# A change to a kernel

A Trainium2 kernel in Tile. Each change is traced through the code before it is run; then its result is given, and at the end why.

## The inputs

From the reference program:

~~~python
D_MODEL = 1024
BATCH = 1
SEQ = 512
DEPTH = 1
DEC_BATCH = 1
DEC_SEQ = 1024
PAST_LEN = 128
MLA_HEADS = 8
QK_NOPE = 128
QK_ROPE = 64
QK_HEAD = QK_NOPE + QK_ROPE
V_HEAD = 128
Q_LORA = 384
KV_LORA = 256
MLA_WIDTH = MLA_HEADS * V_HEAD
ROPE_THETA = 10000.0
Q_BLOCK = 128
SSM_EXPAND = 2
SSM_INNER = SSM_EXPAND * D_MODEL
SSM_HEADDIM = 64
SSM_HEADS = SSM_INNER // SSM_HEADDIM
SSM_GROUPS = 4
SSM_STATE = 128
SSM_CONV_DIM = SSM_INNER + 2 * SSM_GROUPS * SSM_STATE
CONV_WIDTH = 5
CHUNK = 128
EPS = 1e-6
IN_SIZES = (Q_LORA, KV_LORA, QK_ROPE, MLA_WIDTH,
            SSM_INNER, SSM_CONV_DIM, SSM_HEADS, SSM_HEADS,
            D_MODEL, D_MODEL)
N_IN = Q_LORA + KV_LORA + QK_ROPE + MLA_WIDTH + SSM_INNER + SSM_CONV_DIM + 2 * SSM_HEADS + 2 * D_MODEL
kernel_name = 'hybrid_mla_ssd_gated_encoder'
~~~

The reference program's inputs, by name, type and shape:

~~~text
x_prompt: float32 [1, 512, 1024]
x_sample: float32 [1, 1024, 1024]
c_prompt: float32 [1, 1024]
c_sample: float32 [1, 1024]
norm_g: float32 [1, 1024]
w_ada: float32 [1, 1024, 3072]
b_ada: float32 [1, 3072]
w_in: float32 [1, 1024, 8960]
q_a_norm: float32 [1, 384]
w_q_up: float32 [1, 384, 1536]
kv_a_norm: float32 [1, 256]
w_kv_up: float32 [1, 256, 2048]
q_norm: float32 [1, 192]
k_norm: float32 [1, 192]
w_proj_a: float32 [1, 1024, 1024]
conv_w: float32 [1, 5, 3072]
conv_b: float32 [1, 3072]
dt_bias_f: float32 [1, 32]
dt_bias_b: float32 [1, 32]
a_log_f: float32 [1, 32]
a_log_b: float32 [1, 32]
d_f: float32 [1, 32]
d_b: float32 [1, 32]
ssm_norm: float32 [1, 2048]
w_proj_b: float32 [1, 2048, 1024]
w_out: float32 [1, 1024, 1024]
~~~

## The kernel

This version passes the check below. Parts that the changes do not touch are left out, as marked.

~~~python
from itertools import chain
import numpy as np
import concourse.bass as bass
import concourse.tile as tile
from concourse import bacc as _bacc, mybir
from concourse.bass_utils import run_bass_kernel_spmd
F32 = mybir.dt.float32
F32R = mybir.dt.float32r
U8 = mybir.dt.uint8
AF = mybir.ActivationFunctionType
ALU = mybir.AluOpType
AX = mybir.AxisListType
PSUM = bass.MemoryType.PSUM
DRAM = bass.MemoryType.DRAM
P = 128
T = 1536
W = 512
NW = 3
DM = 1024
KD = 8
H = 8
NOPE = 128
ROPE = 64
QH = 192
G = 4
E = 8
HH = 2
PPB = 10
RP = 0
RM0, RM1 = 0.45, 0.45
LAG = 1
SBB = 2
GI = 2
STG = 3
KRB = 2
ASC = 0.85
PHB = 3
VLAG = 2
ABB = 4
HLEAD = 2
SLAG = 0
XPB = 1
T1B = 1
TMPB = 1
STB = 1
MODV = ["ABABABAB"] * 3
NV = (0, 1)
LXQ = "s"
ORDER = "a0 l0 n0 l1 m00 a1 n1 w l2 m01 m10 b00 b10 m11 n2 b01 b11 m20 m21 b02 b12"
POOLSUB = ()
HEAD = 0
PEND = 0
NSTEP = 1
NY = 1
cuts = (1, 7, 14, 21, 28)
EBB = 2
WV = "SAV"
SB0 = 1
XDP = (0, 0, 0, 0, 0)
COFF = 3
DOFF = 3
# ... lines 62 to 64 left out
KSB = 2
GTB = 1
NCH = 12
EPS = 1e-6
SEQS = ((0, 512), (512, 1024))
COLS = {}
_off = 0
for _n, _c in (("norm_g", 8), ("b_ada", 24), ("q_a", 3), ("kv_a", 2), ("conv_b", 24), ("conv_w", 120),
               ("ssm_norm", 16), ("d_f", 16), ("d_b", 16), ("qn", 1), ("kn", 1)):
    COLS[_n] = (_off, _c)
    _off += _c
NCOLS = _off
BLK_KRDT = 5
BLK_GATE = 6
BLK_Z = 14
BLK_XS = 30
BLK_B = 46
BLK_C = 50
BLK_GA = 54
BLK_GB = 62
NBLK = 70
def _body(nc, tc, A, O):
    V, S, GP, PE = nc.vector, nc.scalar, nc.gpsimd, nc.tensor
    pools = []
    def pool(name, bufs=1, space=None, side="left"):
        cm = tc.tile_pool(name=name, bufs=bufs, side=side) if space is None else tc.tile_pool(name=name, bufs=bufs, space=space)
        p = cm.__enter__()
        pools.append((name, cm))
        return p
    def close(*names):
        for name in names:
            i = max(i for i, (n, _) in enumerate(pools) if n == name)
            pools.pop(i)[1].__exit__(None, None, None)
    def r32(ap):
        return ap.bitcast(F32)
    def sub(out, a, b):
        V.tensor_tensor(out, a, b, op=ALU.subtract)
    def mm3(out, ah, al, bh, bl, first, last):
        PE.matmul(out, lhsT=ah, rhs=bh, start=first, stop=False)
        PE.matmul(out, lhsT=ah, rhs=bl, start=False, stop=False)
        PE.matmul(out, lhsT=al, rhs=bh, start=False, stop=last)
    def rstd(out, ss, n):
        S.activation(out, ss, AF.Ln, bias=epsc, scale=1.0 / n)
        S.activation(out, out, AF.Exp, scale=-0.5)
    const = pool("const")
    dram = pool("dram", space=DRAM)
    cols = const.tile([P, NCOLS], F32, name="cols")
    nc.sync.dma_start(out=cols, in_=A["cols"])
    rows = const.tile([P, 256], F32, name="rows")
    nc.sync.dma_start(out=rows, in_=A["rows"].partition_broadcast(P))
    cmat = const.tile([P, 5, P], F32, name="cmat")
    nc.sync.dma_start(out=cmat, in_=A["cmat"])
    maskb = const.tile([P, P], U8, name="maskb")
    ident, triF, triB, selL, selF = (cmat[:, i, :] for i in range(5))
    V.tensor_scalar(maskb, triF, -1.0, 1.0, op0=ALU.mult, op1=ALU.add)
    ones = const.tile([P, P], F32, name="ones")
    V.memset(ones, 1.0)
    epsc = const.tile([P, 1], F32, name="epsc")
    V.memset(epsc, EPS)
    half = const.tile([P, 8], F32, name="half")
    V.memset(half, -0.5)
    neg = const.tile([P, 8], F32, name="neg")
    V.memset(neg, -1.0)
    def col(name, i=0, n=1):
        o = COLS[name][0] + i
        return cols[:, o:o + n]
    cT = const.tile([P, KD, 2], F32, name="cT")
    nc.sync.dma_start(out=cT, in_=A["cT"])
    sc = const.tile([P, KD, 2], F32, name="sc")
    V.tensor_scalar(cT, cT, 0.5, None, op0=ALU.mult)
    S.activation(sc, cT, AF.Tanh)
    V.scalar_tensor_tensor(sc, sc, 1.0, cT, op0=ALU.add, op1=ALU.mult)
    cwh = const.tile([P, 144], F32, name="cwh")
    V.tensor_scalar(cwh, cols[:, COLS["conv_b"][0]:COLS["conv_b"][0] + 144], 0.5, None, op0=ALU.mult)
    dsum = const.tile([P, 16], F32, name="dsum")
    V.tensor_tensor(dsum, col("d_f", 0, 16), col("d_b", 0, 16), op=ALU.add)
    gqk = const.tile([P, 1], F32, name="gqk")
    V.tensor_tensor(gqk, col("qn"), col("kn"), op=ALU.mult)
    mod = const.tile([P, 2, KD, 2], F32, name="mod")
    gate = const.tile([P, KD, 2], F32, name="gate")
    qcT = [[dram.tile([P, W], F32, name=f"qcT{i}_{w}") for w in range(NW)] for i in range(5)]
    qnT = [[dram.tile([P, W], F32, name=f"qnT{i}_{w}") for w in range(NW)] for i in range(5)]
    krD = dram.tile([P, NCH, ROPE], F32, name="krD")
    sgA = [[dram.tile([P, W], F32, name=f"sgA{i}_{w}") for w in range(NW)] for i in range(8)]
    tga = [[dram.tile([P, W], F32, name=f"tga{i}_{w}") for w in range(NW)] for i in range(8)]
    tgb = [[dram.tile([P, W], F32, name=f"tgb{i}_{w}") for w in range(NW)] for i in range(8)]
    rsD = [[dram.tile([W], F32, name=f"rsD{i}_{w}") for w in range(NW)] for i in range(8)]
    aT = [[dram.tile([P, W], F32, name=f"aT{i}_{w}") for w in range(NW)] for i in range(8)]
    yT = [[dram.tile([P, W], F32, name=f"yT{i}_{w}") for w in range(NW)] for i in range(16)]
    arD = [dram.tile([64, P], F32, name=f"arD{c}") for c in range(NCH)]
    dtD = dram.tile([P, 4, 2, G, NCH * E], F32, name="dtD")
    xbD = [[dram.tile([P, W + P], F32, name=f"xbD{g}_{c}") for c in range(NCH)] for g in range(G)]
    sbD = [[dram.tile([P, W], F32, name=f"sbD{g}_{c}") for c in range(NCH)] for g in range(G)]
    scH = const.tile([P, KD, 2], F32R, name="scH")
    scL = const.tile([P, KD, 2], F32R, name="scL")
    V.tensor_copy(scH, sc)
    sub(scL, sc, r32(scH))
    hp = pool("hT")
    hH = [hp.tile([P, KD, W], F32R, name=f"hH{w}") for w in range(NW)]
    hL = [hp.tile([P, KD, W], F32R, name=f"hL{w}") for w in range(NW)]
    wp = pool("wp")
    mmp = pool("mmp", bufs=3, space=PSUM)
    smp = pool("smp", bufs=3, space=PSUM)
    pre0 = pool("pre")
    kd = pre0.tile([P, T], F32, name="kd", bufs=1)
    p0 = pool("p0")
    xts = []
    def load_x(w):
        xt = p0.tile([P, KD, W], F32, name="xt", bufs=3)
        for q in range(2):
            dict(s=nc.sync, a=nc.scalar, g=nc.gpsimd)[LXQ].dma_start(out=xt[:, 4 * q:4 * q + 4, :], in_=A["xT"][w, :, 4 * q:4 * q + 4, :])
        xts.append(xt)
    def norm_x(w):
        xt = xts[w]
        ss = p0.tile([P, W], F32, name="ss", bufs=2)
        eng = V if w in NV else GP
        for k in range(KD):
            if k == 0:
                S.activation(ss, xt[:, k, :], AF.Square)
            else:
                sq = p0.tile([P, W], F32, name="sq", bufs=3)
                S.activation(sq, xt[:, k, :], AF.Square)
                eng.tensor_tensor(ss, ss, sq, op=ALU.add)
        ps = smp.tile([P, W], F32, name="sm")
        PE.matmul(ps, lhsT=ones, rhs=ss, start=True, stop=True)
        rs = p0.tile([P, W], F32, name="rs", bufs=1)
        rstd(rs, ps, DM)
        V.tensor_tensor(xt, xt, rs.unsqueeze(1).broadcast_to([P, KD, W]), op=ALU.mult)
    def ada(hf):
        pss = [mmp.tile([2, W], F32, name="mm") for _ in range(2)]
        for k in range(KD):
            for j in range(2):
                o = (8 * j + 4 * hf) * P
                wa = p0.tile([P, W], F32, name="wa", bufs=8)
                nc.sync.dma_start(out=wa, in_=A["w_ada"][k, :, o:o + W])
                PE.matmul(pss[j], lhsT=sc[:, k, :], rhs=wa, start=k == 0, stop=k == KD - 1)
        pt = smp.tile([P, 2, 4, 2], F32, name="sm")
        for j in range(2):
            row = p0.tile([P, W], F32, name="row", bufs=1)
            S.copy(row[:2], pss[j])
            for m in range(4):
                PE.transpose(out=pt[:, j, m, :], in_=row[:2, m * P:(m + 1) * P], identity=ident[:2, :2])
        kk = slice(4 * hf, 4 * hf + 4)
        b4 = lambda name, i: col(name, i + 4 * hf, 4).unsqueeze(2).broadcast_to([P, 4, 2])
        V.tensor_tensor(mod[:, 1, kk], pt[:, 1], b4("b_ada", 8), op=ALU.add)
        V.scalar_tensor_tensor(mod[:, 1, kk], mod[:, 1, kk], 1.0, b4("norm_g", 0), op0=ALU.add, op1=ALU.mult)
        V.tensor_tensor(mod[:, 0, kk], pt[:, 0], b4("b_ada", 0), op=ALU.add)
    def modulate(w, hf):
        xt = xts[w]
        s = 0 if w == 0 else 1
        for k in range(4 * hf, 4 * hf + 4):
            if MODV[w][k] == "A":
                S.activation(xt[:, k, :], xt[:, k, :], AF.Identity, bias=mod[:, 0, k, s:s + 1], scale=mod[:, 1, k, s:s + 1])
                V.tensor_copy(hH[w][:, k, :], xt[:, k, :])
            else:
                V.tensor_scalar(xt[:, k, :], xt[:, k, :], mod[:, 1, k, s:s + 1], mod[:, 0, k, s:s + 1], op0=ALU.mult, op1=ALU.add)
                S.copy(hH[w][:, k, :], xt[:, k, :])
            (GP if (w, k) in POOLSUB else V).tensor_tensor(hL[w][:, k, :], xt[:, k, :], r32(hH[w][:, k, :]), op=ALU.subtract)
    def wsplit(src):
        ws = wp.tile([P, 4, P], F32, name="ws", bufs=2)
        nc.sync.dma_start(out=ws, in_=src)
        a = wp.tile([P, 4, P], F32R, name="wh", bufs=3)
        b = wp.tile([P, 4, P], F32R, name="wl", bufs=3)
        S.copy(a, ws)
        sub(b, ws, r32(a))
        return a, b
    wA = wB = None
    def ahead():
        nonlocal wA, wB
        wA = list(zip(*(wsplit(A["w_in"][BLK_KRDT, hf]) for hf in range(2))))
        wB = []
        for hf in range(2):
            ws = wp.tile([P, 4, P], F32, name="ws", bufs=2)
            nc.sync.dma_start(out=ws, in_=A["w_in"][0, hf])
            a, b = (p0.tile([P, W], F32, name="wa", bufs=8).bitcast(F32R).rearrange("p (k c) -> p k c", k=4) for _ in range(2))
            S.copy(a, ws)
            sub(b, ws, r32(a))
            wB.append((a, b))
        wB = list(zip(*wB))
    def begin(q, w):
        wh, wl = (wA, wB)[q]
        ps = mmp.tile([P, W], F32, name="mm")
        for k in range(KD):
            mm3(ps, wh[k // 4][:, k % 4, :], wl[k // 4][:, k % 4, :], hH[w][:, k, :], hL[w][:, k, :], k == 0, k == KD - 1)
        if q == 0:
            S.copy(kd[:, w * W:(w + 1) * W], ps)
        else:
            t = pre0.tile([P, W], F32, name="ft", bufs=2)
            S.copy(t, ps)
            nc.sync.dma_start(out=qcT[0][w], in_=t)
    for op in ORDER.split():
        dict(l=load_x, n=norm_x, a=ada, m=modulate, w=ahead, b=begin)[op[0]](*map(int, op[1:]))
    close("p0")
    yp = pool("yp", bufs=2, space=PSUM)
    p1 = pool("p1")
    pS = pool("pb", side="right")
    def wblock(blk):
        return zip(*(wsplit(A["w_in"][blk, hf]) for hf in range(2)))
    def gate_ada(q):
        ps = smp.tile([2, W], F32, name="sm")
        for k in range(KD):
            wa = p1.tile([P, W], F32, name="raw0", bufs=1)
            nc.sync.dma_start(out=wa, in_=A["w_ada"][k, :, 16 * P + q * W:16 * P + (q + 1) * W])
            hl = p1.tile([P, 2 * W], F32, name="raw1", bufs=1).bitcast(F32R)
            ah, al = hl[:, :W], hl[:, W:]
            S.copy(ah, wa)
            sub(al, wa, r32(ah))
            mm3(ps, scH[:, k, :], scL[:, k, :], ah, al, k == 0, k == KD - 1)
            yield
        row = tmp("ft")
        S.copy(row[:2], ps)
        pt = smp.tile([P, 4, 2], F32, name="sm")
        for m in range(4):
            PE.transpose(out=pt[:, m, :], in_=row[:2, m * P:(m + 1) * P], identity=ident[:2, :2])
        gt = gate[:, 4 * q:4 * q + 4, :]
        V.tensor_tensor(gt, pt, col("b_ada", 16 + 4 * q, 4).unsqueeze(2).broadcast_to([P, 4, 2]), op=ALU.add)
        V.tensor_scalar(gt, gt, 0.5, None, op0=ALU.mult)
    def inproj_steps(blk, evac):
        wh, wl = wblock(blk)
        for w in range(NW):
            ps = mmp.tile([P, W], F32, name="mm")
            for k in range(KD):
                mm3(ps, wh[k // 4][:, k % 4, :], wl[k // 4][:, k % 4, :], hH[w][:, k, :], hL[w][:, k, :], k == 0, k == KD - 1)
            evac(w, ps)
            yield
    def inproj(blk, evac):
        for _ in inproj_steps(blk, evac):
            pass
    def tmp(name="tmp"):
        return dict(tmp=pS, ft=pre0).get(name, p1).tile([P, W], F32, name=name, bufs=TMPB if name == "tmp" else 2)
    free = [kd]
    def chtile():
        return free.pop() if free else p1.tile([P, T], F32, name="ch", bufs=5)
    def rms_cols(tiles, gains, ss, n, w, dst):
        ws_ = slice(w * W, (w + 1) * W)
        ps = smp.tile([P, W], F32, name="sm")
        PE.matmul(ps, lhsT=ones, rhs=ss, start=True, stop=True)
        rs = tmp("zt")
        rstd(rs, ps, n)
        for t, g, d in zip(tiles, gains, dst):
            V.scalar_tensor_tensor(t[:, ws_], t[:, ws_], g, rs, op0=ALU.mult, op1=ALU.mult)
            nc.sync.dma_start(out=d[w], in_=t[:, ws_])
    def norm_qc():
        def squares(w, js):
            f = lambda: pS.tile([P, 2, HH, P], F32, name="ab", bufs=ABB).rearrange("p d h l -> p (d h l)")
            if len(js) == 2:
                ss, sq, ts = f(), f(), [f(), f()]
            else:
                ss = p1.tile([P, 2 * W], F32, name="raw1", bufs=1)
                ss, sq = ss[:, :W], ss[:, W:]
                ts = [tmp("ft"), tmp("ft"), p1.tile([P, W], F32, name="raw0", bufs=1)]
            for i, j in enumerate(js):
                nc.sync.dma_start(out=ts[i], in_=qcT[j][w])
                if i == 0:
                    S.activation(ss, ts[i], AF.Square)
                else:
                    S.activation(sq, ts[i], AF.Square)
                    V.tensor_tensor(ss, ss, sq, op=ALU.add)
            return ss, ts
        def scaled(w, js, ss, ts):
            ps = smp.tile([P, W], F32, name="sm")
            PE.matmul(ps, lhsT=ones, rhs=ss, start=True, stop=True)
            rstd(ss, ps, len(js) * P)
            for i, j in enumerate(js):
                V.scalar_tensor_tensor(ts[i], ts[i], col("kv_a" if len(js) == 2 else "q_a", i), ss, op0=ALU.mult, op1=ALU.mult)
                nc.sync.dma_start(out=qnT[j][w], in_=ts[i])
        last = None
        for item in [(w, js) for w in range(NW) for js in ((3, 4), (0, 1, 2))]:
            now = (*item, *squares(*item))
            yield
            if last:
                scaled(*last)
                yield
            last = now
        scaled(*last)
    def evsplit(hi, lo, src):
        S.copy(hi, src)
        sub(lo, src, r32(hi))
    def early():
        nonlocal p2c, qtab, krr, skr, wk0
        p2c = pool("p2c", side="right")
        qtab = p2c.tile([P, 8, 4, 32], F32, name="qtab")
        krr = p2c.tile([P, NCH, ROPE], F32, name="krr")
        skr = p2c.tile([P, NCH], F32, name="skr")
# ... lines 349 to 352 left out
        for tab, ro in ((ktab, 192), (qtab, 128)):
            for j, (tr, g0) in enumerate(((0, 0), (0, 32), (1, 32), (1, 0))):
                V.scalar_tensor_tensor(tab[:, :, j, :], rope[:, :, tr, :], -1.0 if j == 2 else 1.0,
                                       rows[:, ro + g0:ro + g0 + 32].unsqueeze(1).broadcast_to([P, 8, 32]), op0=ALU.mult, op1=ALU.mult)
        kr = cb[:, 0:768].rearrange("p (b r) -> p b r", b=NCH)
        nc.sync.dma_start(out=kr, in_=krD)
        krt = cb[:, 768:1536].rearrange("p (b r) -> p b r", b=NCH)
        kra = p1.tile([P, 2 * W], F32, name="raw1", bufs=1)[:, 0:768].rearrange("p (b r) -> p b r", b=NCH)
        S.activation(krt, kr, AF.Square)
        V.tensor_reduce(skr, krt, axis=AX.X, op=ALU.add)
        for (o, n) in SEQS:
            b0, nb = o // P, n // P
            bb = slice(b0, b0 + nb)
            V.tensor_tensor(kra[:, bb, :], kr[:, bb, :], ktab[:, :nb, 0:2, :].rearrange("p b t r -> p b (t r)"), op=ALU.mult)
            V.tensor_tensor(krt[:, bb, 0:32], kr[:, bb, 32:64], ktab[:, :nb, 2, :], op=ALU.mult)
            V.tensor_tensor(krt[:, bb, 32:64], kr[:, bb, 0:32], ktab[:, :nb, 3, :], op=ALU.mult)
        V.tensor_tensor(krr, kra, krt, op=ALU.add)
        load_qc(0, 0)
        wk0 = kv_weights(p2c, 0)
    QC = {}
    def loadsplit(pl, srcs, w):
        n = 6 if pl is p3 else 1
        hi = pl.tile([P, 4, W], F32R, name="hi", bufs=n)
        lo = pl.tile([P, 4, W], F32R, name="lo", bufs=n)
        for j in range(4):
            sg = pl.tile([P, W], F32, name="sg", bufs=4 if pl is p3 else 2)
            nc.sync.dma_start(out=sg, in_=srcs[j][w])
            evsplit(hi[:, j, :], lo[:, j, :], sg)
        return hi, lo
    def wq(src):
        ws = p3w.tile([P, 4, P], F32, name="ws", bufs=2)
        nc.sync.dma_start(out=ws, in_=src)
        a = p3w.tile([P, 4, P], F32R, name="wh", bufs=3)
        b = p3w.tile([P, 4, P], F32R, name="wl", bufs=3)
        evsplit(a, b, ws)
        return a, b
    def stage(src, n=W):
        sg = p2c.tile([P, W], F32, name="stg", bufs=STG)
        nc.sync.dma_start(out=sg[:, :n], in_=src)
        return sg[:, :n]
    def kv_weights(pl, hd):
        wkh = pl.tile([P, 2, 256], F32R, name="wkh", bufs=1 if pl is p2c else 2)
        wkl = pl.tile([P, 2, 256], F32R, name="wkl", bufs=1 if pl is p2c else 2)
        for k in range(2):
            evsplit(wkh[:, k, :], wkl[:, k, :], stage(A["w_kv"][hd, k], 256))
        return wkh, wkl
    def load_qc(si, w):
        o, n = SEQS[si]
        pq = p2c if (si, w) != (1, 0) else p2
        qh = pq.tile([P, 5, W], F32R, name="qh", bufs=1)
        ql = pq.tile([P, 5, W], F32R, name="ql", bufs=1)
        for j in (3, 4, 0, 1, 2):
            evsplit(qh[:, j, :], ql[:, j, :], stage(qnT[j][o // W + w]))
        QC[si, w] = (qh, ql)
    p2c = qtab = krr = skr = p2 = spp = wk0 = p3 = p3w = None
    NDT = 2 * G * NCH * E
    ND = G * NCH * E
# ... lines 410 to 417 left out
    for q in range(3):
        ps = smp.tile([P, 4, P], F32, name="sm")
        for i in range(4):
            c = q * 4 + i
            PE.transpose(out=ps[:, i, :], in_=kd[:, c * P:(c + 1) * P], identity=ident)
        S.copy(kr[:, q * 4:(q + 1) * 4, :], ps[:, :, 0:ROPE])
        for d in range(2):
            V.tensor_tensor(dtr[:, d, :, q * 4:(q + 1) * 4, :],
                            ps[:, :, 64 + 32 * d:96 + 32 * d].rearrange("p c (g e) -> p g c e", g=G),
                            rows[:, 32 * d:32 * d + 32].rearrange("p (g e) -> p g e", g=G).unsqueeze(2).broadcast_to([P, G, 4, E]),
                            op=ALU.add)
    nc.sync.dma_start(out=krD, in_=kr)
    x = fl(dtr)
    u = s0[:, NDT:]
    V.scalar_tensor_tensor(u, x, -1.0, x, op0=ALU.mult, op1=ALU.max)
    S.activation(u, u, AF.Exp, scale=-1.0)
    zz = s1[:, :NDT]
    V.tensor_scalar(zz, u, 2.0, None, op0=ALU.add)
    V.reciprocal(zz, zz)
    V.tensor_tensor(zz, zz, u, op=ALU.mult)
    z2 = u
    V.tensor_tensor(z2, zz, zz, op=ALU.mult)
# ... lines 440 to 443 left out
    V.scalar_tensor_tensor(pq, pq, 1.0, zz, op0=ALU.add, op1=ALU.mult)
    V.tensor_scalar(x, x, 0.0, None, op0=ALU.max)
    dt = fl(dta[0])
    V.scalar_tensor_tensor(dt, pq, 2.0, x, op0=ALU.mult, op1=ALU.add)
    ea = pS.tile([P, 2, P], F32, name="cu", bufs=2)[:, 0, 0:64]
# ... lines 449 to 455 left out
    for d, (tri, sel) in enumerate(((triF, selL), (triB, selF))):
        ps = smp.tile([P, ND], F32, name="sm")
        PE.matmul(ps, lhsT=tri, rhs=a[:, d].rearrange("p g c e -> p (g c e)"), start=True, stop=True)
        ac = dta[1][:, d].rearrange("p g c e -> p (g c e)")
        S.copy(ac, ps)
        pl = smp.tile([P, ND], F32, name="sm")
        PE.matmul(pl, lhsT=sel, rhs=ac, start=True, stop=True)
        dc = dta[2][:, d].rearrange("p g c e -> p (g c e)")
        V.tensor_tensor(dc, pl, ac, op=ALU.subtract)
        V.tensor_scalar(dc, dc, 0.0, None, op0=ALU.min)
# ... lines 466 to 474 left out
    for c in range(NCH):
        ps = smp.tile([64, P], F32, name="sm")
        PE.transpose(out=ps, in_=act[:, c, :], identity=ident)
        ar = pS.tile([P, 2, P], F32, name="cu", bufs=2)[0:64, 0]
# ... lines 479 to 482 left out
            def ev(w, ps):
                t = tmp("ft")
                S.copy(t, ps)
                nc.sync.dma_start(out=qcT[i][w], in_=t)
            return inproj_steps(i, ev)
        elif kind == "gate":
            def ev(w, ps):
                t = tmp("ft")
                S.activation(t, ps, AF.Tanh, scale=0.5)
                V.scalar_tensor_tensor(t, t, 1.0, ps, op0=ALU.add, op1=ALU.mult)
                nc.sync.dma_start(out=sgA[i][w], in_=t)
# ... lines 494 to 496 left out
            def ev(w, ps):
                t = tmp("ft")
                S.activation(t, ps, AF.Tanh, scale=0.5)
                nc.sync.dma_start(out=dst[i][w], in_=t)
            return inproj_steps((BLK_GA if kind == "ga" else BLK_GB) + i, ev)
    fillers = [("qc", i) for i in range(5)] + [(k, i) for k in ("gate", "ga", "gb") for i in range(8)]
    def conv_block(blk, out):
        tix = blk - BLK_XS
        raw1 = None
        def ev(w, ps):
            nonlocal raw1
            if w == 0:
                raw = p1.tile([P, W], F32, name="raw0", bufs=1)
                S.copy(raw, ps)
                conv(raw, 0, 512)
            else:
                if w == 1:
                    raw1 = p1.tile([P, 2 * W], F32, name="raw1", bufs=1)
                S.copy(raw1[:, (w - 1) * W:w * W], ps)
                if w == 2:
                    conv(raw1, 512, 1024)
        def conv(raw, o, n):
            acc = out[:, o:o + n]
            S.activation(acc, raw, AF.Identity, bias=cwh[:, tix:tix + 1], scale=cwh[:, 24 + 48 + tix:24 + 48 + tix + 1])
            for k in (1, 3, 0, 4):
                d = k - 2
                lo, hi = max(0, -d), min(n, n - d)
                V.scalar_tensor_tensor(acc[:, lo:hi], raw[:, lo + d:hi + d], cwh[:, 24 + 24 * k + tix:24 + 24 * k + tix + 1],
                                       acc[:, lo:hi], op0=ALU.mult, op1=ALU.add)
            S.activation(raw, acc, AF.Tanh)
            V.scalar_tensor_tensor(acc, raw, 1.0, acc, op0=ALU.add, op1=ALU.mult)
        inproj(blk, ev)
    pending = []
    for g in range(G):
# ... lines 531 to 541 left out
        dg = pS.tile([P, 4, 2, NCH, E], F32, name="dg", bufs=1)
        nc.sync.dma_start(out=dg.rearrange("p f d c e -> p f d (c e)"), in_=dtD[:, :, :, g, :])
        dt_, ac_, dd_, cd_ = (dg[:, i] for i in range(4))
        def tok(c, name, bufs):
            cs_ = slice(c * P, (c + 1) * P)
            px = smp.tile([P, W], F32, name="sm")
            for i in range(4):
                PE.transpose(out=px[:, i * P:(i + 1) * P], in_=xs[i][:, cs_], identity=ident)
            pb = smp.tile([P, P], F32, name="sm")
            PE.transpose(out=pb, in_=Bt[:, cs_], identity=ident)
            xb = pS.tile([P, W + P], F32, name=name, bufs=bufs)
            S.copy(xb[:, :W], px)
            S.copy(xb[:, W:], pb)
            return xb
        def weighted(px, d, c):
            xd = tmp()
            (GP if XDP[d] else V).tensor_tensor(xd.rearrange("p (e q) -> p e q", e=E), px.rearrange("p (e q) -> p e q", e=E),
                            dd_[:, d, c, :].unsqueeze(2).broadcast_to([P, E, 64]), op=ALU.mult)
            return xd
        def advance(st, ps, d, c, new):
            if st is None:
                S.copy(new, ps)
            else:
                (GP if XDP[2 + d] else V).tensor_tensor(new.rearrange("p (e q) -> p e q", e=E), st.rearrange("p (e q) -> p e q", e=E),
                                cd_[:, d, c, :].unsqueeze(2).broadcast_to([P, E, 64]), op=ALU.mult)
                V.tensor_tensor(new, new, ps, op=ALU.add)
            return new
        def prepass(o, n):
            c0, c1 = o // P, (o + n) // P
            st = None
            for c in range(c1 - 1, c0, -1):
                xb = tok(c, "xp", XPB)
                nc.sync.dma_start(out=xbD[g][c], in_=xb)
                xd = weighted(xb[:, :W], 1, c)
                ps = smp.tile([P, W], F32, name="sm")
                PE.matmul(ps, lhsT=xb[:, W:], rhs=xd, start=True, stop=True)
                st = advance(st, ps, 1, c, p1.tile([P, W], F32, name="raw0", bufs=1) if st is None else st)
                nc.sync.dma_start(out=sbD[g][c - 1], in_=st)
                yield
        def mainpass(o, n):
# ... lines 582 to 584 left out
            def head(c):
# ... lines 586 to 588 left out
                else:
                    xb = pS.tile([P, W + P], F32, name="xb", bufs=2)
# ... lines 591 to 593 left out
                if c < c1 - 1:
                    sb = pS.tile([P, W], F32, name="sb", bufs=SBB)
                    nc.sync.dma_start(out=sb, in_=sbD[g][c])
                pc = smp.tile([P, P], F32, name="sm")
                PE.matmul(pc, lhsT=Bt[:, cs_], rhs=Ct[:, cs_], start=True, stop=True)
                cu = pS.tile([P, 2, P], F32, name="cu", bufs=2)
# ... lines 600 to 602 left out
            def decays(c):
                eb = {}
                for d in [0] * (c > c0) + [1] * (c < c1 - 1):
                    eb[d] = pS.tile([P, 4, P], F32, name="eb", bufs=EBB)
                    r0 = 32 * d + 8 * g
                    for j in range(2):
                        nc.sync.dma_start(out=eb[d][j * 64:j * 64 + 64],
                                          in_=arD[c][r0:r0 + 8, :].rearrange("(i j) l -> j i l", j=2)[j].partition_broadcast(64))
                    S.activation(eb[d], eb[d], AF.Exp)
                stt[c]["eb"] = eb
            def carried(c):
                cs_ = slice(c * P, (c + 1) * P)
                eb = stt[c]["eb"]
                for d in sorted(eb):
                    st = stt[c]["sb" if d else "sf"]
                    ps = smp.tile([P, 4, P], F32, name="sm")
                    for i in range(4):
                        PE.matmul(ps[:, i, :], lhsT=st[:, i * P:(i + 1) * P], rhs=Ct[:, cs_], start=True, stop=True)
                    V.tensor_tensor(eb[d], eb[d], ps, op=ALU.mult)
                if len(eb) == 2:
                    (GP if XDP[4] else V).tensor_tensor(eb[1], eb[1], eb[0], op=ALU.add)
                stt[c]["off"] = eb[max(eb)]
            def state(c):
                stt[c]["sf"] = sf[0]
                if c < c1 - 1:
                    xd = weighted(stt[c]["xt"], 0, c)
                    ps = smp.tile([P, W], F32, name="sm")
                    PE.matmul(ps, lhsT=stt[c]["bt"], rhs=xd, start=True, stop=True)
                    sf[0] = advance(sf[0], ps, 0, c, pS.tile([P, W], F32, name="stf", bufs=2))
            def weights(c, u):
                cu = stt[c]["cu"]
                e0 = u * HH
                ab = pS.tile([P, 2, HH, P], F32, name="ab", bufs=ABB)
# ... lines 636 to 640 left out
                wt = pS.tile([P, HH, P], F32, name="wt", bufs=LAG + 2)
                t1 = pS.tile([P, HH, P], F32, name="t1", bufs=T1B)
# ... lines 643 to 656 left out
                        (GP if WV[2] == "P" else V).scalar_tensor_tensor(wt[:, e], cu[:, 0, :], dt_[:, 0, c, e0 + e:e0 + e + 1], t1[:, e], op0=ALU.mult, op1=ALU.add)
                else:
                    (GP if WV[2] == "P" else V).tensor_tensor(wt, wt, t1, op=ALU.add)
# ... lines 660 to 663 left out
            def products(c, u):
                e0 = u * HH
                wt = stt.pop((c, u))
                if u == 0:
                    stt[c]["py"] = yp.tile([P, 4, P], F32, name="py")
                py = stt[c]["py"]
                for e in range(e0, e0 + HH):
                    j = e % 2
                    PE.matmul(py[j * 64:j * 64 + 64, e // 2, :], lhsT=stt[c]["xt"][:, e * 64:e * 64 + 64], rhs=wt[:, e - e0, :], start=True, stop=True)
            def tail(c):
                cs_ = slice(c * P, (c + 1) * P)
                off = stt[c]["off"]
                V.tensor_tensor(off, off, stt[c]["py"], op=ALU.add)
                for i in range(4):
                    V.scalar_tensor_tensor(xs[i][:, cs_], xs[i][:, cs_], dsum[:, 4 * g + i:4 * g + i + 1], off[:, i, :],
                                           op0=ALU.mult, op1=ALU.add)
# ... lines 680 to 702 left out
        def filling():
            for i in range(cuts[g], cuts[g + 1]):
                yield from filler(*fillers[i])
        fill = filling()
        due = 0.0
        def feed(n):
            nonlocal due
            due += n
            while due >= 1:
                due -= 1
                next(fill, None)
        for _ in prepass(*SEQS[0]):
            feed(RP)
        pre = prepass(*SEQS[1])
        for i, _ in enumerate(mainpass(*SEQS[0])):
# ... lines 718 to 720 left out
        for _ in pre:
            pass
        for _ in mainpass(*SEQS[1]):
            feed(RM1)
        for _ in fill:
# ... lines 726 to 731 left out
        if g == G - 1:
            t = p1.tile([P, 2 * W], F32, name="raw1", bufs=1)
            ss = [t[:, :W], t[:, W:], p1.tile([P, W], F32, name="raw0", bufs=1)]
        else:
            ss = [pS.tile([P, 4, P], F32, name="eb", bufs=EBB).rearrange("p i l -> p (i l)") for _ in range(2)] + \
                 [pS.tile([P, W], F32, name="sb", bufs=SBB)]
        for i in range(4):
            def zev(w, ps, i=i, xs=xs, ss=ss):
                ws_ = slice(w * W, (w + 1) * W)
                t = tmp("zt")
                S.activation(t, ps, AF.Tanh, scale=0.5)
                V.scalar_tensor_tensor(t, t, 1.0, ps, op0=ALU.add, op1=ALU.mult)
                V.scalar_tensor_tensor(xs[i][:, ws_], t, 0.5, xs[i][:, ws_], op0=ALU.mult, op1=ALU.mult)
                q = tmp("zt") if i else ss[w]
                S.activation(q, xs[i][:, ws_], AF.Square)
                if i:
                    V.tensor_tensor(ss[w], ss[w], q, op=ALU.add)
            for _ in inproj_steps(BLK_Z + 4 * g + i, zev):
                next(beside, None)
        for _ in beside:
# ... lines 752 to 759 left out
        for _ in filler(*f):
# ... lines 761 to 766 left out
    def merge(*lists):
        out = []
        for r, l in enumerate(lists):
            scale, l = l if isinstance(l, tuple) else (1.0, l)
            out += [((i + 0.5) / len(l) * scale, r, i, f) for i, f in enumerate(l)]
        for _, _, _, f in sorted(out, key=lambda x: x[:3]):
            f()
    QR, KV, PT, GT = {}, {}, {}, {}
    def q_raw(si, pr, w):
        st = {}
        def start():
            if w == 0:
                wqh = p2.tile([P, 3, 384], F32R, name="wqh", bufs=1)
                wql = p2.tile([P, 3, 384], F32R, name="wql", bufs=1)
                for k in range(3):
                    evsplit(wqh[:, k, :], wql[:, k, :], stage(A["w_q"][pr, k], 384))
                QR[si, pr, "w"] = (wqh, wql)
            st["ssq"] = p2.tile([P, 4, 2], F32, name="ssq", bufs=2)
            st["qrw"] = p2.tile([P, 4, 2, P], F32, name="qrw", bufs=2)
            st["qrr"] = p2.tile([P, 4, 2, P], F32, name="qrr", bufs=2)
            st["qy"] = p2.tile([P, 4, 2, ROPE], F32, name="qy", bufs=1)
            st["qx"] = p2.tile([P, 4, 2, ROPE], F32, name="qx", bufs=1)
        def block(b):
# ... lines 790 to 792 left out
            ps = spp.tile([P, W], F32, name="sp")
# ... lines 794 to 796 left out
            sq = p2.tile([P, 2, QH], F32, name="sq", bufs=2)
# ... lines 798 to 806 left out
        def finish():
            rq = p2.tile([P, 4, 2], F32, name="rq", bufs=4)
            rqn = p2.tile([P, 4, 2], F32, name="rqn", bufs=4)
            V.tensor_scalar(st["ssq"], st["ssq"], QH * EPS, None, op0=ALU.add)
            GP.tensor_tensor(rq, st["ssq"], half[:, 0:8].rearrange("p (b h) -> p b h", h=2), op=ALU.pow)
            GP.tensor_tensor(rqn, rq, neg.rearrange("p (b h) -> p b h", h=2), op=ALU.mult)
            for d in range(2):
                GP.tensor_tensor(st["qrr"].rearrange("p b h d -> p (b h) d")[:, :, 64 * d:64 * d + 64],
                                 st["qy"].rearrange("p b h r -> p (b h) r"), st["qx"].rearrange("p b h r -> p (b h) r"), op=ALU.add)
            QR[si, pr, w] = (st["qrw"], st["qrr"], rq, rqn)
        return [start] + [lambda b=b: block(b) for b in range(4)] + [finish]
    def kv_prep(si, hd):
# ... lines 819 to 821 left out
        def weights():
            wk["w"] = wk0 if (si, hd) == (0, 0) else kv_weights(p2, hd)
        th.append(weights)
        for w in range(n // W):
            st = {}
            def half_window(w, b2, st):
                wkh, wkl = wk["w"]
                qh, ql = QC[si, w]
                if b2 == 0:
                    st["vh"] = p2.tile([P, 4, P], F32R, name="vh", bufs=4)
                    st["vl"] = p2.tile([P, 4, P], F32R, name="vl", bufs=4)
                    st["ssk"] = p2.tile([P, 4], F32, name="ssk", bufs=2)
                    st["krw"] = p2.tile([P, 4, P], F32, name="krw", bufs=KRB)
                ps = spp.tile([P, 2, 256], F32, name="sp")
# ... lines 836 to 841 left out
                sq = p2.tile([P, 2, QH], F32, name="sq", bufs=2)
# ... lines 843 to 846 left out
            def scale(w, st):
                rk = p2.tile([P, 4], F32, name="rk", bufs=2)
                bw = slice(o // P + w * 4, o // P + w * 4 + 4)
                V.tensor_tensor(st["ssk"], st["ssk"], skr[:, bw], op=ALU.add)
                V.tensor_scalar(st["ssk"], st["ssk"], 1.0 / QH, EPS, op0=ALU.mult, op1=ALU.add)
                GP.tensor_tensor(rk, st["ssk"], half[:, 0:4], op=ALU.pow)
                rkb = rk.unsqueeze(2).broadcast_to([P, 4, P])
                GP.tensor_tensor(st["krw"], st["krw"], rkb, op=ALU.mult)
                st["ks"] = p2.tile([P, 4, P], F32, name="ks", bufs=KSB)
                for d in range(2):
                    GP.tensor_tensor(st["ks"][:, :, 64 * d:64 * d + 64], krr[:, bw], rk.unsqueeze(2).broadcast_to([P, 4, ROPE]), op=ALU.mult)
            def turn_n(w, st):
                kh = p2.tile([P, W], F32R, name="kh", bufs=4)
                kl = p2.tile([P, W], F32R, name="kl", bufs=4)
                pn = spp.tile([P, W], F32, name="sp")
                for b in range(4):
                    PE.transpose(out=pn[:, b * P:(b + 1) * P], in_=st["krw"][:, b], identity=ident)
                evsplit(kh, kl, pn)
                st["k"] = (kh, kl)
            def turn_r(w, st):
                kx = p2.tile([P, W], F32R, name="kx", bufs=4)
                pk = spp.tile([P, W], F32, name="sp")
                for b in range(4):
                    PE.transpose(out=pk[:, b * P:(b + 1) * P], in_=st["ks"][:, b], identity=ident)
                S.copy(kx, pk)
                sub(kx[64:128], pk[64:128], r32(kx[64:128]))
                KV[si, hd, w] = (*st["k"], kx, st["vh"], st["vl"])
# ... lines 874 to 876 left out
    def scores(u):
# ... lines 878 to 882 left out
        def turn_n():
            qrw, qrr, rq, rqn = QR[si, hd // 2, w]
            nh = p2.tile([P, W], F32R, name="nh", bufs=2)
            nl = p2.tile([P, W], F32R, name="nl", bufs=2)
            pn = spp.tile([P, W], F32, name="sp")
            for b in range(4):
                PE.transpose(out=pn[:, b * P:(b + 1) * P], in_=qrw[:, b, h], identity=ident)
            S.activation(nh, pn, AF.Copy, scale=gqk)
            V.scalar_tensor_tensor(nl, pn, gqk, r32(nh), op0=ALU.mult, op1=ALU.subtract)
            st["n"] = (nh, nl)
        def turn_r():
            qrw, qrr, rq, rqn = QR[si, hd // 2, w]
            xh = p2.tile([P, W], F32R, name="xh", bufs=2)
            xl = p2.tile([64, W], F32R, name="xl", bufs=2)
            pk = spp.tile([P, W], F32, name="sp")
            for b in range(4):
                PE.transpose(out=pk[:, b * P:(b + 1) * P], in_=qrr[:, b, h], identity=ident)
            S.copy(xh, pk)
            sub(xl, pk[0:64], r32(xh[0:64]))
            st["x"] = (xh, xl)
            PT[u] = []
            st["su"] = p2.tile([P, nw, 4], F32, name="su", bufs=4)
        def block(b):
# ... lines 906 to 908 left out
            sm = p2.tile([P, 8], F32, name="smx", bufs=8)
            sps = []
            for k in range(nw):
                out = spp.tile([P, W], F32, name="sp")
# ... lines 913 to 924 left out
            pp = [p2.tile([P, W], F32, name="pp", bufs=PPB) for _ in range(nw)]
# ... lines 926 to 928 left out
        def gates():
# ... lines 930 to 933 left out
            pt = spp.tile([4, P], F32, name="sp")
            PE.transpose(out=pt, in_=su[:, 0], identity=ident)
            rt = p2.tile([4, P], F32, name="rt", bufs=2)
            S.copy(rt, pt)
            nc.sync.dma_start(out=rsD[hd][o // W + w].rearrange("(b q) -> b q", b=4), in_=rt)
            rb = p2.tile([P, W], F32, name="rb", bufs=1)
            nc.sync.dma_start(out=rb, in_=rsD[hd][o // W + w].partition_broadcast(P))
            gt = p2.tile([P, W], F32, name="gt", bufs=GTB)
# ... lines 942 to 946 left out
    def values(u):
# ... lines 948 to 951 left out
        def turn(sbk):
            tp = tpp.tile([P, W], F32, name="tp")
            for b in range(4):
                PE.transpose(out=tp[:, b * P:(b + 1) * P], in_=PT[u][b][sbk // 4][:, sbk % 4 * P:(sbk % 4 + 1) * P], identity=ident)
            ph = p2.tile([P, W], F32R, name="ph", bufs=PHB)
            pl = p2.tile([P, W], F32R, name="pl", bufs=PHB)
            evsplit(ph, pl, tp)
            st[sbk] = (ph, pl)
        def block(sbk):
            if sbk == 0:
                st["po"] = pop.tile([P, W], F32, name="po")
            vh, vl = KV[si, hd, sbk // 4][3:]
            mm3(st["po"], vh[:, sbk % 4, :], vl[:, sbk % 4, :], *st[sbk], sbk == 0, sbk == nb - 1)
            if sbk == nb - 1:
                gt = GT.pop(u)
                V.scalar_tensor_tensor(gt, st["po"], 0.5, gt, op0=ALU.mult, op1=ALU.mult)
                nc.sync.dma_start(out=aT[hd][o // W + w], in_=gt)
# ... lines 969 to 980 left out
    def prep(i, *fs):
        extra[max(i, first)][0] += fs
# ... lines 983 to 1031 left out
    mmp = pool("mm3", bufs=6, space=PSUM)
    p3 = pool("p3")
    acc = [p3.tile([P, KD, W], F32, name=f"acc{w}") for w in range(NW)]
    def product(ps, ws, ys, ks):
        for k in ks:
            (wh, wl), (yh, yl) = ws[k // 4], ys[k // 4]
            mm3(ps, wh[:, k % 4, :], wl[:, k % 4, :], yh[:, k % 4, :], yl[:, k % 4, :], k == ks[0], k == ks[-1])
    ys = [y0]
    for sweep in ((0,), (1, 2)):
        for m in range(8):
            ww = wq(A["w_pb"][0, m]) if sweep[0] or m else w0
            for w in sweep:
                ps = mmp.tile([P, W], F32, name="mm")
# ... lines 1045 to 1048 left out
    for kq in range(1, 4):
        ys = [loadsplit(p3, yT[4 * kq:4 * kq + 4], w) for w in range(NW)]
        for m in range(8):
            ww = wq(A["w_pb"][kq, m])
            for w in range(NW):
                ps = mmp.tile([P, W], F32, name="mm")
                product(ps, [ww], [ys[w]], range(4))
                V.tensor_tensor(acc[w][:, m, :], acc[w][:, m, :], ps, op=ALU.add)
                if kq == 3:
                    t = p3.tile([P, W], F32, name="tg", bufs=4)
                    nc.sync.dma_start(out=t, in_=tgb[m][w])
                    V.scalar_tensor_tensor(acc[w][:, m, :], t, 1.0, acc[w][:, m, :], op0=ALU.add, op1=ALU.mult)
    for kq in range(2):
        ys = [loadsplit(p3, aT[4 * kq:4 * kq + 4], w) for w in range(NW)]
        for m in range(8):
            ww = wq(A["w_pa"][kq, m])
            for w in range(NW):
                ps = mmp.tile([P, W], F32, name="mm")
                product(ps, [ww], [ys[w]], range(4))
                t = p3.tile([P, W], F32, name="tg", bufs=4)
# ... lines 1069 to 1072 left out
    for w in range(NW):
        for q in range(2):
            hi = p3.tile([P, 4, W], F32R, name="hi", bufs=6)
            lo = p3.tile([P, 4, W], F32R, name="lo", bufs=6)
# ... lines 1077 to 1079 left out
    for m in range(8):
        ww = [wq(A["w_out"][q, m]) for q in range(2)]
        for w in range(NW):
            s = 0 if w == 0 else 1
            ps = mmp.tile([P, W], F32, name="mm")
            product(ps, ww, mg[2 * w:2 * w + 2], range(8))
            t = p3.tile([P, W], F32, name="tg", bufs=4)
# ... lines 1087 to 1090 left out
def _rope_tables():
    half = ROPE // 2
    inv = np.exp(np.float32(-np.log(10000.0)) * np.arange(half, dtype=np.float32) / np.float32(half)).astype(np.float32)
    ang = np.arange(1024, dtype=np.float32)[:, None] * inv[None, :]
    t = np.stack([np.cos(ang), np.sin(ang)], 1).astype(np.float32)
    return np.ascontiguousarray(t.reshape(8, P, 2, half).transpose(1, 0, 2, 3))
def _constants():
    i = np.arange(P)
    ident = np.eye(P, dtype=np.float32)
    triF = (i[:, None] <= i[None, :]).astype(np.float32)
    triB = (i[:, None] >= i[None, :]).astype(np.float32)
    selL = np.zeros((P, P), np.float32)
    selL[P - 1] = 1.0
    selF = np.zeros((P, P), np.float32)
    selF[0] = 1.0
    cmat = np.ascontiguousarray(np.stack([ident, triF, triB, selL, selF], 1))
    return cmat, _rope_tables()
def _layout(d):
    d = {k: np.asarray(v) for k, v in d.items()}
    col = lambda v: v.reshape(-1, P).T
# ... lines 1111 to 1121 left out
    w_ada = d["w_ada"][0].reshape(KD, P, 3 * DM)
# ... lines 1123 to 1134 left out
def kernel(**inputs):
    arrays = _layout(inputs)
    nc = _bacc.Bacc("TRN2", target_bir_lowering=False, num_devices=1)
    A = {k: nc.dram_tensor(k, v.shape, mybir.dt.from_np(v.dtype), kind="ExternalInput").ap() for k, v in arrays.items()}
    O = {"oT": nc.dram_tensor("oT", (NW, 8, P, W), F32, kind="ExternalOutput").ap()}
    with tile.TileContext(nc) as tc:
        _body(nc, tc, A, O)
    if not nc.is_finalized():
        nc.finalize()
    r = run_bass_kernel_spmd(nc, [arrays], core_ids=[0])
    y = r.results[0]["oT"].transpose(0, 3, 1, 2).reshape(T, DM)
    return (np.ascontiguousarray(y[:512])[None], np.ascontiguousarray(y[512:])[None])
~~~

## The check

Each version is built for the chip and then run in the instruction-level simulator with its race detector on. The run must end, and the outputs must be finite and agree with the reference within bounds. A version can fail by a data race, a semaphore race, a deadlock, NaN or inf, wrong values, a read of memory that it has not written, or a refusal by the build. The simulator fills memory that was never written with NaN and refuses most reads of bytes that still belong to an earlier tile. Tile gives a tile its slot at its first write; tiles of one tag take their slots in the order in which the code first writes them, while other ready work may be reordered; a deadlock over slots is found when the kernel is built. The race detector takes semaphore waits and drains, with what follows from them, as order. Queue order serves between TensorE's matmuls and transposes, except in the row-tile case below; on another engine it does not order a compute instruction's write after an earlier compute instruction's read, whatever the distance. It also counts as data races, when nothing orders them, two engines on one PSUM bank and 32-partition quadrant, reads included; two matmuls from different row tiles of one tiling mode into one bank and quadrant; and two Pool instructions in which different Q7 cores both read or both write the same 16 partitions, the cores being counted from each operand's start partition. A wait on an engine's compute instruction covers its earlier compute instructions. Most reads of SBUF or PSUM bytes last written under another tensor's name are refused, padding included.

## Change 1, to the kernel above

~~~diff
--- before.py
+++ after.py
@@ -46,7 +46,7 @@
 MODV = ["ABABABAB"] * 3
 NV = (0, 1)
 LXQ = "s"
-ORDER = "a0 l0 n0 l1 m00 a1 n1 w l2 m01 m10 b00 b10 m11 n2 b01 b11 m20 m21 b02 b12"
+ORDER = "l0 a0 n0 l1 a1 m00 n1 w m01 l2 b00 b10 m10 m11 n2 b01 b11 m20 m21 b02 b12"
 POOLSUB = ()
 HEAD = 0
 PEND = 0
@@ -62,7 +62,7 @@
 TH0 = 4
 LT0 = 2
 AL0 = 1
-KSB = 2
+KSB = 1
 GTB = 1
 NCH = 12
 EPS = 1e-6
@@ -155,10 +155,6 @@
     dtD = dram.tile([P, 4, 2, G, NCH * E], F32, name="dtD")
     xbD = [[dram.tile([P, W + P], F32, name=f"xbD{g}_{c}") for c in range(NCH)] for g in range(G)]
     sbD = [[dram.tile([P, W], F32, name=f"sbD{g}_{c}") for c in range(NCH)] for g in range(G)]
-    scH = const.tile([P, KD, 2], F32R, name="scH")
-    scL = const.tile([P, KD, 2], F32R, name="scL")
-    V.tensor_copy(scH, sc)
-    sub(scL, sc, r32(scH))
     hp = pool("hT")
     hH = [hp.tile([P, KD, W], F32R, name=f"hH{w}") for w in range(NW)]
     hL = [hp.tile([P, KD, W], F32R, name=f"hL{w}") for w in range(NW)]
@@ -168,7 +164,7 @@
     pre0 = pool("pre")
     kd = pre0.tile([P, T], F32, name="kd", bufs=1)
     p0 = pool("p0")
-    xts = []
+    xts, rxs = [], []
     def load_x(w):
         xt = p0.tile([P, KD, W], F32, name="xt", bufs=3)
         for q in range(2):
@@ -176,7 +172,7 @@
         xts.append(xt)
     def norm_x(w):
         xt = xts[w]
-        ss = p0.tile([P, W], F32, name="ss", bufs=2)
+        ss = p0.tile([P, W], F32, name="ss", bufs=3)
         eng = V if w in NV else GP
         for k in range(KD):
             if k == 0:
@@ -187,39 +183,37 @@
                 eng.tensor_tensor(ss, ss, sq, op=ALU.add)
         ps = smp.tile([P, W], F32, name="sm")
         PE.matmul(ps, lhsT=ones, rhs=ss, start=True, stop=True)
-        rs = p0.tile([P, W], F32, name="rs", bufs=1)
-        rstd(rs, ps, DM)
-        V.tensor_tensor(xt, xt, rs.unsqueeze(1).broadcast_to([P, KD, W]), op=ALU.mult)
+        rstd(ss, ps, DM)
+        rxs.append(ss)
+    def columns(ps, row):
+        GP.memset(row, 0.0)
+        for r in (slice(0, 2), slice(64, 66)):
+            S.copy(row[r], ps[r])
+        pt = smp.tile([P, 4, 66], F32, name="sm")
+        for m in range(4):
+            PE.transpose(out=pt[:, m, :], in_=row[:66, m * P:(m + 1) * P], identity=ident[:66, :66])
+        return pt[:, :, 0:2], pt[:, :, 64:66]
     def ada(hf):
-        pss = [mmp.tile([2, W], F32, name="mm") for _ in range(2)]
+        ps = mmp.tile([P, W], F32, name="mm")
         for k in range(KD):
+            wa = p0.tile([P, 2, W], F32, name="wa", bufs=4)
+            nc.sync.dma_start(out=wa, in_=A["w_ada"][k].rearrange("p (j c) -> p j c", j=3)[:, 0:2, hf * W:(hf + 1) * W])
             for j in range(2):
-                o = (8 * j + 4 * hf) * P
-                wa = p0.tile([P, W], F32, name="wa", bufs=8)
-                nc.sync.dma_start(out=wa, in_=A["w_ada"][k, :, o:o + W])
-                PE.matmul(pss[j], lhsT=sc[:, k, :], rhs=wa, start=k == 0, stop=k == KD - 1)
-        pt = smp.tile([P, 2, 4, 2], F32, name="sm")
-        for j in range(2):
-            row = p0.tile([P, W], F32, name="row", bufs=1)
-            S.copy(row[:2], pss[j])
-            for m in range(4):
-                PE.transpose(out=pt[:, j, m, :], in_=row[:2, m * P:(m + 1) * P], identity=ident[:2, :2])
+                PE.matmul(ps[64 * j:64 * j + 2], lhsT=sc[:, k, :], rhs=wa[:, j, :], start=k == 0, stop=k == KD - 1)
+        pt = columns(ps, p0.tile([P, W], F32, name="row", bufs=1))
         kk = slice(4 * hf, 4 * hf + 4)
         b4 = lambda name, i: col(name, i + 4 * hf, 4).unsqueeze(2).broadcast_to([P, 4, 2])
-        V.tensor_tensor(mod[:, 1, kk], pt[:, 1], b4("b_ada", 8), op=ALU.add)
+        V.tensor_tensor(mod[:, 1, kk], pt[1], b4("b_ada", 8), op=ALU.add)
         V.scalar_tensor_tensor(mod[:, 1, kk], mod[:, 1, kk], 1.0, b4("norm_g", 0), op0=ALU.add, op1=ALU.mult)
-        V.tensor_tensor(mod[:, 0, kk], pt[:, 0], b4("b_ada", 0), op=ALU.add)
+        V.tensor_tensor(mod[:, 0, kk], pt[0], b4("b_ada", 0), op=ALU.add)
     def modulate(w, hf):
         xt = xts[w]
         s = 0 if w == 0 else 1
         for k in range(4 * hf, 4 * hf + 4):
-            if MODV[w][k] == "A":
-                S.activation(xt[:, k, :], xt[:, k, :], AF.Identity, bias=mod[:, 0, k, s:s + 1], scale=mod[:, 1, k, s:s + 1])
-                V.tensor_copy(hH[w][:, k, :], xt[:, k, :])
-            else:
-                V.tensor_scalar(xt[:, k, :], xt[:, k, :], mod[:, 1, k, s:s + 1], mod[:, 0, k, s:s + 1], op0=ALU.mult, op1=ALU.add)
-                S.copy(hH[w][:, k, :], xt[:, k, :])
-            (GP if (w, k) in POOLSUB else V).tensor_tensor(hL[w][:, k, :], xt[:, k, :], r32(hH[w][:, k, :]), op=ALU.subtract)
+            sh = mod[:, 0, k, s:s + 1]
+            V.scalar_tensor_tensor(xt[:, k, :], xt[:, k, :], mod[:, 1, k, s:s + 1], rxs[w], op0=ALU.mult, op1=ALU.mult)
+            S.activation(hH[w][:, k, :], xt[:, k, :], AF.Identity, bias=sh)
+            V.scalar_tensor_tensor(hL[w][:, k, :], xt[:, k, :], sh, r32(hH[w][:, k, :]), op0=ALU.add, op1=ALU.subtract)
     def wsplit(src):
         ws = wp.tile([P, 4, P], F32, name="ws", bufs=2)
         nc.sync.dma_start(out=ws, in_=src)
@@ -236,7 +230,8 @@
         for hf in range(2):
             ws = wp.tile([P, 4, P], F32, name="ws", bufs=2)
             nc.sync.dma_start(out=ws, in_=A["w_in"][0, hf])
-            a, b = (p0.tile([P, W], F32, name="wa", bufs=8).bitcast(F32R).rearrange("p (k c) -> p k c", k=4) for _ in range(2))
+            ab = p0.tile([P, 2, W], F32, name="wa", bufs=4).bitcast(F32R).rearrange("p j (k c) -> p j k c", k=4)
+            a, b = ab[:, 0], ab[:, 1]
             S.copy(a, ws)
             sub(b, ws, r32(a))
             wB.append((a, b))
@@ -261,23 +256,19 @@
     def wblock(blk):
         return zip(*(wsplit(A["w_in"][blk, hf]) for hf in range(2)))
     def gate_ada(q):
-        ps = smp.tile([2, W], F32, name="sm")
-        for k in range(KD):
-            wa = p1.tile([P, W], F32, name="raw0", bufs=1)
-            nc.sync.dma_start(out=wa, in_=A["w_ada"][k, :, 16 * P + q * W:16 * P + (q + 1) * W])
-            hl = p1.tile([P, 2 * W], F32, name="raw1", bufs=1).bitcast(F32R)
-            ah, al = hl[:, :W], hl[:, W:]
-            S.copy(ah, wa)
-            sub(al, wa, r32(ah))
-            mm3(ps, scH[:, k, :], scL[:, k, :], ah, al, k == 0, k == KD - 1)
+        ps = smp.tile([P, W], F32, name="sm")
+        for k in range(0, KD, 2):
+            wa = p1.tile([P, 2 * W], F32, name="raw1", bufs=1)
+            nc.sync.dma_start(out=wa.rearrange("p (k c) -> p k c", k=2),
+                              in_=A["w_ada"][k:k + 2, :, 16 * P + q * W:16 * P + (q + 1) * W].rearrange("k p c -> p k c"))
             yield
-        row = tmp("ft")
-        S.copy(row[:2], ps)
-        pt = smp.tile([P, 4, 2], F32, name="sm")
-        for m in range(4):
-            PE.transpose(out=pt[:, m, :], in_=row[:2, m * P:(m + 1) * P], identity=ident[:2, :2])
+            for j in range(2):
+                PE.matmul(ps[64 * j:64 * j + 2], lhsT=sc[:, k + j, :], rhs=wa[:, j * W:(j + 1) * W], start=k == 0, stop=k == KD - 2)
+            yield
+        pt = columns(ps, tmp("ft"))
         gt = gate[:, 4 * q:4 * q + 4, :]
-        V.tensor_tensor(gt, pt, col("b_ada", 16 + 4 * q, 4).unsqueeze(2).broadcast_to([P, 4, 2]), op=ALU.add)
+        V.tensor_tensor(gt, pt[0], col("b_ada", 16 + 4 * q, 4).unsqueeze(2).broadcast_to([P, 4, 2]), op=ALU.add)
+        V.tensor_tensor(gt, gt, pt[1], op=ALU.add)
         V.tensor_scalar(gt, gt, 0.5, None, op0=ALU.mult)
     def inproj_steps(blk, evac):
         wh, wl = wblock(blk)
~~~

### Trace

1. The diff, hunk by hunk.
- `ORDER`: the prologue calls are reordered; this touches tags "xt", "ss", "wa", "row", "mm", "sm".
- `KSB` 2→1: tag "ks" in `p2` gets one slot.
- `scH`/`scL` are removed from `const`.
- `rxs` is a new list.
- "ss" gets bufs 3; `rstd` now writes `ss`; tag "rs" and the scaling of `xt` are removed.
- `columns` is new: a Pool memset of `row`, two ScalarE copies, four 66-row transposes into an "sm" tile `[P,4,66]`.
- `ada`: one "mm" tile with two groups at partitions 0:2 and 64:66; "wa" becomes `[P,2,W]`, bufs 4.
- `modulate`: three new instructions per k.
- `ahead`: `a` and `b` are halves of one "wa" tile.
- `gate_ada`: fp32 matmuls from "raw1", two groups in one "sm" tile, extra yields.

2. `ORDER` dependencies. `m00` needs `xts[0]` (l0), `rxs[0]` (n0) and `mod[:, :, 0:4]` (a0), all earlier. `m01` needs a1, which is earlier. `b00` and `b10` follow `w`, `m00`, `m01`. `m10` and `m11` follow n1 and precede `b01`. `m20` and `m21` follow l2 and n2 and precede `b02`. `rxs` is appended in the order n0, n1, n2, so `rxs[w]` matches window w. Every reader has its writer earlier in the string.

3. Slots in `p0`. "xt" has three tiles in three slots, and so has "ss", so the longer life of `ss` through `modulate` blocks nothing. "wa" has 8 tiles in a0, 8 in a1 and 2 in `ahead`. Each `ada` tile is freed after its two matmuls, which wait only for `sc` and an "mm" slot. The two `ahead` tiles stay until `b12` and no "wa" tile follows them. "row" has one slot; a1's memset waits for a0's transposes, which depend on nothing later. "mm" order is a0, a1, b00…, each freed by its own copies. No cycle forms.

4. Space in `p0`, per partition. "wa" was 8×2048 bytes and is 4×4096, 16 KiB both times. "ss" gains 2 KiB and "rs" gives back 2 KiB. `const` loses two small tiles, "ks" loses 2 KiB, and "raw1" keeps its `[P, 2*W]` shape. In PSUM `[P,4,66]` fp32 is 1056 bytes, inside one 2048-byte bank, and `ada` holds one "mm" bank rather than two. Nothing grows.

5. The `ada` load. `w_ada` is `reshape(KD, P, 3 * DM)`, so j=3 gives c=1024. The slice `[:, 0:2, hf*512:(hf+1)*512]` starts at column 1024j+512hf. The old offset was `(8*j+4*hf)*128` = 1024j+512hf. For hf=1, j=1 both give 1536..2048.

6. Do the two interleaved groups in one bank clear each other? At k=0, j=0 `start=True` writes partitions 0:2, and j=1 `start=True` writes 64:66. The Trainium skill, "PSUM — Partial Sum Buffer", states that a first matmul clears the written-bits of the bank only on the 32-partition quadrants it writes, and that groups in different quadrants of one bank are independent. These are quadrants 0 and 2. For k=1..7 both groups accumulate, with `stop` at k=7. Both use K=128 from partition 0, so they share a row tile and differ only in column tile. The Trainium skill, "TensorE: Matmul & The Clock Gate", gives 64 as an allowed start for the output column position. The sums stay apart.

7. `columns`: who writes what is read? `GP.memset(row, 0.0)` covers all of `row` in SBUF, which Pool may write. `S.copy(row[r], ps[r])` reads only partitions 0:2 and 64:66 of `ps`, which the matmuls wrote over all 512 columns. The transposes read `row[:66]`, where rows 2..63 are zeros under the name of this tile. `ident[:66,:66]` is an identity. Each output `pt[:, m, :]` is `[128,66]` at byte 264m, 4-byte aligned, the last ending at 1056. A later transpose may clear bits, not data, and nothing accumulates there. `pt[:, :, 0:2]` is j=0 (shift, `b_ada` 0) and `pt[:, :, 64:66]` is j=1 (scale, `b_ada` 8), as before. Memset, copies and transposes access one tile, so Tile places semaphores between them. The memset is a single instruction starting at partition 0, so each Q7 core keeps its own 16 partitions against neighbouring Pool work. `pt` is read by VectorE alone, one PSUM input per instruction.

8. `norm_x`. The matmul reads `ss`, then the `Ln` activation reads `ps` and overwrites `ss`. The write depends on the matmul's output, so it follows the read. The value equals the old `rs`, the same on every partition.

9. `modulate` arithmetic. `xt = (xt*scale)*rstd`, then `hH = xt + sh` rounded to float32r, then `hL = (xt + sh) - hH`. The old value was `(xt*rstd)*scale + sh`; only rounding order differs. All operands start at partition 0 in SBUF, and `bias=sh` is a `[P,1]` fp32 pointer. `xt` is written once and read twice afterwards, each k once per window. Removing the "rs" multiply drops no wait, since `rxs[w]` is now read directly.

10. `ahead`. `ab` is `[P,2,4,128]` as float32r. `S.copy(a, ws)` writes half 0 and `sub(b, ws, r32(a))` writes half 1, both before `begin` reads `wh[k // 4][:, k % 4, :]`. Both halves are fully written under this tile.

11. `gate_ada` values. k runs 0, 2, 4, 6. The DMA places chunks k and k+1 in halves j=0 and 1, with DRAM viewed "p k c" and partitions on dim 0. Group j uses `sc[:, k + j, :]`, starts at k=0 and stops at k=6 = `KD - 2`. Group 0 sums even chunks and group 1 odd chunks. `gt = pt[0] + b`, `+ pt[1]`, `× 0.5` gives the full sum in plain fp32. `scH`/`scL` appear in the printed code only here.

12. Can the new yields deadlock? "raw1" has one slot and is now held across a yield between its DMA and its matmuls; before, it was written and read within one step. `ps` holds an "sm" slot from the first matmul through 8 yields in all, as it did across 8 before. A cycle needs another "raw1" tile written at that yield on which these matmuls depend, directly or through its readers. `beside` is stepped inside `inproj_steps(BLK_Z…)`, which uses "mm", "zt" and `ss`; `ss` lives in "raw1" only for g = G−1. The lines that drive `gate_ada` and build `beside` are left out, so the pairing cannot be traced. After the loop `ps`, then `pt`, need two of three "sm" slots, as before; "ft" has two.

13. `KSB = 1`. `scale` writes `ks` and `turn_r` reads it. One slot is enough if each `turn_r` is issued before anything that depends on the next `scale`'s write. `GP.tensor_tensor(st["ks"]…)` of the next window waits for the four transposes of the previous `turn_r`, and Pool work queued behind it waits too. A cycle needs those transposes to sit behind something fed by that Pool work. The order of `scale`, `turn_n` and `turn_r` in `kv_prep` and the merge is left out. The printed lines show no such cycle.

14. Weighing. Values, indices, written bytes and space close in steps 2 to 11. The riskiest new access is the pair of interleaved accumulation groups in one bank, closed by `ps[64 * j:64 * j + 2]`, which puts them in quadrants 0 and 2. What remains possible is a slot deadlock on "ks" or "raw1" in omitted scheduling lines, then a build refusal of the 66-row transpose or the offset matmul output. Neither follows from a printed line, so the forecast is a pass.

Verdict before the run: it passes the check (chance of passing: 66 in 100).

### Result

The version passed the check.

## Why change 1 passed

A near version failed with a data race:

~~~text
PsumBankConflict: PSUM bank conflict (core 0): PE WRITE(sm_459) and the earlier PE WRITE(sm_459) both use PSUM bank 3, partitions 0-31, and nothing orders them: the earlier instruction is PE instruction #20 and engine PE is only synchronized with PE instructions through #16. PSUM collision: two Tensor Engine matmuls from different row tiles (stationary operands at SBUF partitions 0 and 64, tiling mode 32x128) write the same PSUM bank quadrant (partitions 0-127 and 0-127) without ordering. The PE array runs different row tiles of one tiling mode concurrently; on trn2 this is NRT error 1004 (PSUM_COLLISION) at 4 or more fp32 columns per matmul and silently wrong sums at 1-2 columns.
[cut]
~~~

From that version to this one:

~~~diff
--- before.py
+++ after.py
@@ -186,4 +186,12 @@
         rstd(ss, ps, DM)
         rxs.append(ss)
+    def columns(ps, row):
+        GP.memset(row, 0.0)
+        for r in (slice(0, 2), slice(64, 66)):
+            S.copy(row[r], ps[r])
+        pt = smp.tile([P, 4, 66], F32, name="sm")
+        for m in range(4):
+            PE.transpose(out=pt[:, m, :], in_=row[:66, m * P:(m + 1) * P], identity=ident[:66, :66])
+        return pt[:, :, 0:2], pt[:, :, 64:66]
     def ada(hf):
         ps = mmp.tile([P, W], F32, name="mm")
@@ -193,16 +201,10 @@
             for j in range(2):
                 PE.matmul(ps[64 * j:64 * j + 2], lhsT=sc[:, k, :], rhs=wa[:, j, :], start=k == 0, stop=k == KD - 1)
-        pt = smp.tile([P, 2, 4, 2], F32, name="sm")
-        row = p0.tile([P, W], F32, name="row", bufs=1)
-        for j in range(2):
-            r = slice(64 * j, 64 * j + 2)
-            S.copy(row[r], ps[r])
-            for m in range(4):
-                PE.transpose(out=pt[:, j, m, :], in_=row[r, m * P:(m + 1) * P], identity=ident[r, r])
+        pt = columns(ps, p0.tile([P, W], F32, name="row", bufs=1))
         kk = slice(4 * hf, 4 * hf + 4)
         b4 = lambda name, i: col(name, i + 4 * hf, 4).unsqueeze(2).broadcast_to([P, 4, 2])
-        V.tensor_tensor(mod[:, 1, kk], pt[:, 1], b4("b_ada", 8), op=ALU.add)
+        V.tensor_tensor(mod[:, 1, kk], pt[1], b4("b_ada", 8), op=ALU.add)
         V.scalar_tensor_tensor(mod[:, 1, kk], mod[:, 1, kk], 1.0, b4("norm_g", 0), op0=ALU.add, op1=ALU.mult)
-        V.tensor_tensor(mod[:, 0, kk], pt[:, 0], b4("b_ada", 0), op=ALU.add)
+        V.tensor_tensor(mod[:, 0, kk], pt[0], b4("b_ada", 0), op=ALU.add)
     def modulate(w, hf):
         xt = xts[w]
@@ -264,14 +266,8 @@
                 PE.matmul(ps[64 * j:64 * j + 2], lhsT=sc[:, k + j, :], rhs=wa[:, j * W:(j + 1) * W], start=k == 0, stop=k == KD - 2)
             yield
-        row = tmp("ft")
-        pt = smp.tile([P, 2, 4, 2], F32, name="sm")
-        for j in range(2):
-            r = slice(64 * j, 64 * j + 2)
-            S.copy(row[r], ps[r])
-            for m in range(4):
-                PE.transpose(out=pt[:, j, m, :], in_=row[r, m * P:(m + 1) * P], identity=ident[r, r])
+        pt = columns(ps, tmp("ft"))
         gt = gate[:, 4 * q:4 * q + 4, :]
-        V.tensor_tensor(gt, pt[:, 0], col("b_ada", 16 + 4 * q, 4).unsqueeze(2).broadcast_to([P, 4, 2]), op=ALU.add)
-        V.tensor_tensor(gt, gt, pt[:, 1], op=ALU.add)
+        V.tensor_tensor(gt, pt[0], col("b_ada", 16 + 4 * q, 4).unsqueeze(2).broadcast_to([P, 4, 2]), op=ALU.add)
+        V.tensor_tensor(gt, gt, pt[1], op=ALU.add)
         V.tensor_scalar(gt, gt, 0.5, None, op0=ALU.mult)
     def inproj_steps(blk, evac):
~~~

The risk lay in turning two results, at partitions 0:2 and 64:66, into columns of one "sm" tile. The near version transposed `row[r, m * P:(m + 1) * P]` with `r = slice(64 * j, 64 * j + 2)`, so its operands started at SBUF partitions 0 and 64. These are two row tiles, both writing all 128 partitions of one bank.

The message names that: "stationary operands at SBUF partitions 0 and 64". The pair, PE instruction #20 and a later write of `sm_459`, likely lies in the first `ada` call: 16 matmuls come first, then four j=0 transposes.

The rule is in the message and in the Trainium skill, "PSUM — Partial Sum Buffer": different row tiles of one tiling mode may not write one bank and quadrant unordered, and queue order does not serve between them.

`columns` keeps it right with `in_=row[:66, m * P:(m + 1) * P]`. All four transposes start at partition 0, in one row tile, so queue order serves. The wider read takes in rows 2..63, which `GP.memset(row, 0.0)` writes first; no run without it is shown. The kernel before the change was safe because it transposed `row[:2]` for both j.

On a chip. No chip run of this version is shown, and a pass in the simulator leaves that open.

The trace in hindsight. Steps 6 and 7 held what decided it: quadrants 0 and 2 for the groups, and transposes that read `row[:66]`, all from partition 0. Step 7 never tested the transposes for row tiles, the near version's fault, so step 14 ranked another access riskiest. Step 7's "Memset, copies and transposes access one tile, so Tile places semaphores between them" holds across the three engines on `row`, but it does not cover the four transposes among themselves: they get queue order only, enough within one row tile. Step 12 miscounts: the first matmul into `ps` comes after the first `yield`, so `ps` holds its "sm" slot across 7 of the 8 yields. Steps 12 and 13 rested on left-out lines. The result settles that no slot deadlock forms on "raw1" or "ks", and that the build accepts the 66-row transpose and the output at partition 64.

To carry over. When results at different start partitions are transposed or multiplied into one PSUM tile, check each TensorE operand's SBUF start partition, since different row tiles of one tiling mode into one bank and quadrant collide when nothing orders them. If the read is widened to start at partition 0, check that every added row is written first.
